# Row-max pass of both attention phases: causal and window masks moved from TensorE accumulation to a fused VectorE add-and-max

A Trainium2 kernel in raw Bass, reviewed for correctness before it was run.

## The reference

~~~python
import jax, jax.numpy as jnp
from jax import lax
import numpy as np
D_MODEL = 1024
BATCH = 1
SEQ = 2048
DEPTH = 2
N_MIXERS = 3
HEAD_DIM = 64
N_HEADS = D_MODEL // HEAD_DIM
MIX_WIDTH = N_HEADS * HEAD_DIM
Q_BLOCK = 128
ROPE_THETA = 10000.0
NEG_INF = -1e30
PLE_DIM = 256
MAX_POS_OFFSET = 4096
DEEPNORM_ALPHA = (2 * DEPTH) ** 0.25
DEEPNORM_BETA = (8 * DEPTH) ** -0.25
LN_EPS = 1e-5
RMS_EPS = 1e-6
SWA_WINDOW = 128
SWA_KV_HEADS = 4
SWA_GROUP = N_HEADS // SWA_KV_HEADS
SWA_KV = SWA_KV_HEADS * HEAD_DIM
SWA_IN = MIX_WIDTH + 2 * SWA_KV + MIX_WIDTH
MLA_Q_LORA = 384
MLA_KV_LORA = 256
MLA_NOPE = 64
MLA_ROPE = 32
MLA_V = 64
MLA_IN = MLA_Q_LORA + MLA_KV_LORA + MLA_ROPE + MIX_WIDTH
NSA_KV_GROUPS = 4
NSA_GROUP = N_HEADS // NSA_KV_GROUPS
NSA_KV = NSA_KV_GROUPS * HEAD_DIM
CMP_BLOCK = 32
CMP_STRIDE = 16
SEL_BLOCK = 64
N_SEL = 8
SEL_Q_BLOCK = 32
SEL_FORCE = 1e9
NSA_WINDOW = 512
PHI_HIDDEN = 256
NSA_IN = MIX_WIDTH + 6 * NSA_KV + 3 * N_HEADS + MIX_WIDTH
kernel_name = 'hybrid_swa_mla_nsa_deepnorm'
def _layernorm(x, g, b):
    xf = x.astype(jnp.float32)
    mu = xf.mean(-1, keepdims=True)
    var = jnp.square(xf - mu).mean(-1, keepdims=True)
    return ((xf - mu) * lax.rsqrt(var + LN_EPS) * g + b).astype(x.dtype)
def _rmsnorm(x, g):
    xf = x.astype(jnp.float32)
    return (xf * lax.rsqrt(jnp.mean(xf * xf, -1, keepdims=True) + RMS_EPS) * g).astype(x.dtype)
def _rope(x, pos):
    half = x.shape[-1] // 2
    inv = ROPE_THETA ** (-jnp.arange(half, dtype=jnp.float32) / half)
    ang = pos.astype(jnp.float32)[..., None] * inv
    cos = jnp.cos(ang)[:, :, None, :]
    sin = jnp.sin(ang)[:, :, None, :]
    x1 = x[..., :half].astype(jnp.float32)
    x2 = x[..., half:].astype(jnp.float32)
    return jnp.concatenate([x1 * cos - x2 * sin, x2 * cos + x1 * sin], -1).astype(x.dtype)
def _banded_gqa(q, k, v, window, sinks):
    B, S, G, R, D = q.shape
    nb = S // Q_BLOCK
    n_prev = -(-(window - 1) // Q_BLOCK)
    span = (n_prev + 1) * Q_BLOCK
    pad = n_prev * Q_BLOCK
    kp = jnp.pad(k, ((0, 0), (pad, 0), (0, 0), (0, 0)))
    vp = jnp.pad(v, ((0, 0), (pad, 0), (0, 0), (0, 0)))
    qb = q.reshape(B, nb, Q_BLOCK, G, R, D).transpose(1, 0, 2, 3, 4, 5)
    scale = D ** -0.5
    def blk(args):
        b, qblk = args
        start = b * Q_BLOCK
        kb = lax.dynamic_slice_in_dim(kp, start, span, axis=1)
        vb = lax.dynamic_slice_in_dim(vp, start, span, axis=1)
        t = start + jnp.arange(Q_BLOCK)
        j = start - pad + jnp.arange(span)
        mask = (j[None, :] <= t[:, None]) & (j[None, :] > t[:, None] - window) & (j[None, :] >= 0)
        s = jnp.einsum('bqgrd,bkgd->bgrqk', qblk, kb).astype(jnp.float32) * scale
        s = jnp.where(mask, s, NEG_INF)
        if sinks is None:
            pr = jax.nn.softmax(s, axis=-1)
        else:
            snk = jnp.broadcast_to(sinks.astype(jnp.float32).reshape(1, G, R, 1, 1), s.shape[:-1] + (1,))
            pr = jax.nn.softmax(jnp.concatenate([s, snk], -1), axis=-1)[..., :-1]
        return jnp.einsum('bgrqk,bkgd->bqgrd', pr.astype(vb.dtype), vb)
    ob = lax.map(blk, (jnp.arange(nb), qb))
    return ob.transpose(1, 0, 2, 3, 4, 5).reshape(B, S, G, R, D)
def _mla_attention(q_nope, q_rope, k_nope, k_rope, v):
    B, S, H, Dn = q_nope.shape
    Dr = q_rope.shape[-1]
    nb = S // Q_BLOCK
    scale = (Dn + Dr) ** -0.5
    qn = q_nope.reshape(B, nb, Q_BLOCK, H, Dn).transpose(1, 0, 2, 3, 4)
    qr = q_rope.reshape(B, nb, Q_BLOCK, H, Dr).transpose(1, 0, 2, 3, 4)
    kpos = jnp.arange(S)
    def blk(args):
        b, qnb, qrb = args
        t = b * Q_BLOCK + jnp.arange(Q_BLOCK)
        s = (jnp.einsum('bqhd,bkhd->bhqk', qnb, k_nope)
             + jnp.einsum('bqhd,bkd->bhqk', qrb, k_rope)).astype(jnp.float32) * scale
        pr = jax.nn.softmax(jnp.where(kpos[None, :] <= t[:, None], s, NEG_INF), axis=-1)
        return jnp.einsum('bhqk,bkhd->bqhd', pr.astype(v.dtype), v)
    ob = lax.map(blk, (jnp.arange(nb), qn, qr))
    return ob.transpose(1, 0, 2, 3, 4).reshape(B, S, H, v.shape[-1])
def _selected_attention(q, k, v, sel):
    B, S, G, R, D = q.shape
    K = sel.shape[-1]
    n_blk = S // SEL_BLOCK
    nq = S // SEL_Q_BLOCK
    scale = D ** -0.5
    kb = k.reshape(B, n_blk, SEL_BLOCK, G, D).transpose(0, 3, 1, 2, 4)
    vb = v.reshape(B, n_blk, SEL_BLOCK, G, D).transpose(0, 3, 1, 2, 4)
    qb = q.reshape(B, nq, SEL_Q_BLOCK, G, R, D).transpose(1, 0, 2, 3, 4, 5)
    ib = sel.reshape(B, G, nq, SEL_Q_BLOCK, K).transpose(2, 0, 1, 3, 4)
    gather = jax.vmap(jax.vmap(lambda blocks, ids: blocks[ids]))
    offs = jnp.arange(SEL_BLOCK)
    def blk(args):
        b, qblk, iblk = args
        t = b * SEL_Q_BLOCK + jnp.arange(SEL_Q_BLOCK)
        kg = gather(kb, iblk).reshape(B, G, SEL_Q_BLOCK, K * SEL_BLOCK, D)
        vg = gather(vb, iblk).reshape(B, G, SEL_Q_BLOCK, K * SEL_BLOCK, D)
        kpos = (iblk[..., None] * SEL_BLOCK + offs).reshape(B, G, SEL_Q_BLOCK, K * SEL_BLOCK)
        mask = (kpos <= t[None, None, :, None])[:, :, None]
        s = jnp.einsum('bqgrd,bgqkd->bgrqk', qblk, kg).astype(jnp.float32) * scale
        pr = jax.nn.softmax(jnp.where(mask, s, NEG_INF), axis=-1)
        return jnp.einsum('bgrqk,bgqkd->bqgrd', pr.astype(vg.dtype), vg)
    ob = lax.map(blk, (jnp.arange(nq), qb, ib))
    return ob.transpose(1, 0, 2, 3, 4, 5).reshape(B, S, G, R, D)
def _mixer_swa(h, positions, w_in, sinks):
    B, S, _ = h.shape
    proj = h @ w_in
    q, k, v, z = jnp.split(proj, [MIX_WIDTH, MIX_WIDTH + SWA_KV, MIX_WIDTH + 2 * SWA_KV], axis=-1)
    q = _rope(q.reshape(B, S, N_HEADS, HEAD_DIM), positions).reshape(B, S, SWA_KV_HEADS, SWA_GROUP, HEAD_DIM)
    k = _rope(k.reshape(B, S, SWA_KV_HEADS, HEAD_DIM), positions)
    v = v.reshape(B, S, SWA_KV_HEADS, HEAD_DIM)
    o = _banded_gqa(q, k, v, SWA_WINDOW, sinks).reshape(B, S, MIX_WIDTH)
    return o * jax.nn.silu(z)
def _mixer_mla(h, positions, w_in, q_norm, kv_norm, w_uq, w_ukv):
    B, S, _ = h.shape
    proj = h @ w_in
    cq, ckv, kr, z = jnp.split(proj, [MLA_Q_LORA, MLA_Q_LORA + MLA_KV_LORA,
                                      MLA_Q_LORA + MLA_KV_LORA + MLA_ROPE], axis=-1)
    q = (_rmsnorm(cq, q_norm) @ w_uq).reshape(B, S, N_HEADS, MLA_NOPE + MLA_ROPE)
    q_nope = q[..., :MLA_NOPE]
    q_rope = _rope(q[..., MLA_NOPE:], positions)
    kv = (_rmsnorm(ckv, kv_norm) @ w_ukv).reshape(B, S, N_HEADS, MLA_NOPE + MLA_V)
    k_nope = kv[..., :MLA_NOPE]
    v = kv[..., MLA_NOPE:]
    k_rope = _rope(kr[:, :, None, :], positions)[:, :, 0, :]
    o = _mla_attention(q_nope, q_rope, k_nope, k_rope, v).reshape(B, S, MIX_WIDTH)
    return o * jax.nn.silu(z)
def _mixer_nsa(h, positions, w_in, cmp_pos, phi_k1, phi_k2, phi_v1, phi_v2):
    B, S, _ = h.shape
    G, R, D = NSA_KV_GROUPS, NSA_GROUP, HEAD_DIM
    proj = h @ w_in
    cuts = np.cumsum([MIX_WIDTH] + [NSA_KV] * 6 + [3 * N_HEADS]).tolist()
    q, k_c, v_c, k_s, v_s, k_w, v_w, gl, z = jnp.split(proj, cuts, axis=-1)
    q = _rope(q.reshape(B, S, N_HEADS, D), positions).reshape(B, S, G, R, D)
    scale = D ** -0.5
    t_idx = jnp.arange(S)
    n_cmp = (S - CMP_BLOCK) // CMP_STRIDE + 1
    tok = jnp.arange(n_cmp)[:, None] * CMP_STRIDE + jnp.arange(CMP_BLOCK)[None, :]
    def compress(t, w1, w2):
        blocks = t.reshape(B, S, G, D)[:, tok] + cmp_pos[:, None, :]
        flat = blocks.transpose(0, 1, 3, 2, 4).reshape(B, n_cmp, G, CMP_BLOCK * D)
        return jax.nn.silu(flat @ w1) @ w2
    blk_end = tok[:, -1]
    kc = _rope(compress(k_c, phi_k1, phi_k2), positions[:, blk_end])
    vc = compress(v_c, phi_v1, phi_v2)
    cmask = blk_end[None, :] <= t_idx[:, None]
    sc = jnp.einsum('bsgrd,bngd->bgrsn', q, kc).astype(jnp.float32) * scale
    pc = jnp.where(cmask, jax.nn.softmax(jnp.where(cmask, sc, NEG_INF), axis=-1), 0.0)
    o_cmp = jnp.einsum('bgrsn,bngd->bsgrd', pc.astype(vc.dtype), vc)
    n_blk = S // SEL_BLOCK
    n_top = min(N_SEL, n_blk)
    j = jnp.arange(n_blk)
    cstart = tok[:, 0]
    overlap = ((cstart[:, None] < (j[None, :] + 1) * SEL_BLOCK)
               & (cstart[:, None] + CMP_BLOCK > j[None, :] * SEL_BLOCK)).astype(jnp.float32)
    imp = jnp.einsum('bgrsn,nj->bgsj', pc, overlap)
    cur = (t_idx // SEL_BLOCK)[:, None]
    forced = (j[None, :] == 0) | (j[None, :] == cur) | (j[None, :] == cur - 1)
    score = jnp.where(forced, SEL_FORCE, jnp.where(j[None, :] <= cur, imp, -SEL_FORCE))
    _, sel = lax.top_k(score, n_top)
    ks = _rope(k_s.reshape(B, S, G, D), positions)
    o_slc = _selected_attention(q, ks, v_s.reshape(B, S, G, D), sel)
    kw = _rope(k_w.reshape(B, S, G, D), positions)
    o_win = _banded_gqa(q, kw, v_w.reshape(B, S, G, D), NSA_WINDOW, None)
    g = jax.nn.sigmoid(gl.astype(jnp.float32)).astype(h.dtype).reshape(B, S, 3, G, R, 1)
    o = g[:, :, 0] * o_cmp + g[:, :, 1] * o_slc + g[:, :, 2] * o_win
    return o.reshape(B, S, MIX_WIDTH) * jax.nn.silu(z)
def setup_inputs(seed: int = 0) -> dict:
    key = jax.random.key(seed)
    ks = list(jax.random.split(key, 40))
    def nrm(shape, scale):
        return jax.random.normal(ks.pop(), shape, jnp.float32) * scale
    def gain(shape):
        return 1.0 + nrm(shape, 0.02)
    x = nrm((BATCH, SEQ, D_MODEL), 1.0)
    p = nrm((DEPTH, BATCH, SEQ, PLE_DIM), 1.0)
    positions = (jax.random.randint(ks.pop(), (BATCH, 1), 0, MAX_POS_OFFSET, dtype=jnp.int32)
                 + jnp.arange(SEQ, dtype=jnp.int32)[None, :]).astype(jnp.int32)
    return {
        'x': x,
        'p': p,
        'positions': positions,
        'w_out': nrm((DEPTH, MIX_WIDTH, D_MODEL), MIX_WIDTH ** -0.5 * DEEPNORM_BETA),
        'ln_g': gain((DEPTH, D_MODEL)),
        'ln_b': nrm((DEPTH, D_MODEL), 0.02),
        'pe_gate': nrm((DEPTH, D_MODEL, D_MODEL), D_MODEL ** -0.5),
        'pe_proj': nrm((DEPTH, PLE_DIM, D_MODEL), PLE_DIM ** -0.5),
        'l0_w_in': nrm((D_MODEL, SWA_IN), D_MODEL ** -0.5),
        'l0_sinks': nrm((N_HEADS,), 0.5),
        'l1_w_in': nrm((D_MODEL, MLA_IN), D_MODEL ** -0.5),
        'l1_q_norm': gain((MLA_Q_LORA,)),
        'l1_kv_norm': gain((MLA_KV_LORA,)),
        'l1_w_uq': nrm((MLA_Q_LORA, N_HEADS * (MLA_NOPE + MLA_ROPE)), MLA_Q_LORA ** -0.5),
        'l1_w_ukv': nrm((MLA_KV_LORA, N_HEADS * (MLA_NOPE + MLA_V)), MLA_KV_LORA ** -0.5),
        'l2_w_in': nrm((D_MODEL, NSA_IN), D_MODEL ** -0.5),
        'l2_cmp_pos': nrm((CMP_BLOCK, HEAD_DIM), 0.1),
        'l2_phi_k1': nrm((CMP_BLOCK * HEAD_DIM, PHI_HIDDEN), (CMP_BLOCK * HEAD_DIM) ** -0.5),
        'l2_phi_k2': nrm((PHI_HIDDEN, HEAD_DIM), PHI_HIDDEN ** -0.5),
        'l2_phi_v1': nrm((CMP_BLOCK * HEAD_DIM, PHI_HIDDEN), (CMP_BLOCK * HEAD_DIM) ** -0.5),
        'l2_phi_v2': nrm((PHI_HIDDEN, HEAD_DIM), PHI_HIDDEN ** -0.5),
        'l3_w_in': nrm((D_MODEL, SWA_IN), D_MODEL ** -0.5),
        'l3_sinks': nrm((N_HEADS,), 0.5),
    }
def reference(x, p, positions, w_out, ln_g, ln_b, pe_gate, pe_proj,
              l0_w_in, l0_sinks,
              l1_w_in, l1_q_norm, l1_kv_norm, l1_w_uq, l1_w_ukv,
              l2_w_in, l2_cmp_pos, l2_phi_k1, l2_phi_k2, l2_phi_v1, l2_phi_v2,
              l3_w_in, l3_sinks):
    mixers = (_mixer_swa, _mixer_mla, _mixer_nsa)
    layer_params = (
        (l0_w_in, l0_sinks),
        (l1_w_in, l1_q_norm, l1_kv_norm, l1_w_uq, l1_w_ukv),
        (l2_w_in, l2_cmp_pos, l2_phi_k1, l2_phi_k2, l2_phi_v1, l2_phi_v2),
        (l3_w_in, l3_sinks),
    )
    for i in range(DEPTH):
        y = mixers[i % N_MIXERS](x, positions, *layer_params[i]) @ w_out[i]
        x = _layernorm(DEEPNORM_ALPHA * x + y, ln_g[i], ln_b[i])
        x = x + jax.nn.sigmoid(x @ pe_gate[i]) * (p[i] @ pe_proj[i])
    return x
_drawn_inputs = setup_inputs
def setup_inputs(seed=0):
    import zlib
    import numpy as np
    out = dict(_drawn_inputs(seed))
    spreads = {}
    factors = {'l0_sinks': 8.0, 'l1_q_norm': 8.0, 'l1_kv_norm': 8.0, 'l1_w_uq': 3.231}
    for name, (base, spread) in spreads.items():
        noise = np.random.default_rng([zlib.crc32(name.encode()), seed]).standard_normal(out[name].shape)
        drawn = base * np.exp(spread * noise) if base else spread * noise
        out[name] = __import__('jax').numpy.asarray(drawn.astype(out[name].dtype))
    for name, factor in factors.items():
        out[name] = (out[name] * factor).astype(out[name].dtype)
    return out
~~~

## The kernel before

This version passed the check below.

Parts that the change does not touch are left out, as marked.

~~~python
import numpy as np
import concourse.bass as bass
from concourse import mybir
from concourse.alu_op_type import AluOpType as ALU
ACT = mybir.ActivationFunctionType
AX = mybir.AxisListType
F32 = mybir.dt.float32
F32R = mybir.dt.float32r
BF16 = mybir.dt.bfloat16
I32 = mybir.dt.int32
P = 128
D_MODEL = 1024
SEQ = 2048
DEPTH = 2
HEADS = 16
HEAD_DIM = 64
KV_HEADS = 4
GROUP = HEADS // KV_HEADS
Q_LORA = 384
KV_LORA = 256
ROPE = 32
NOPE = 64
PLE = 256
ALPHA = (2 * DEPTH) ** 0.25
LN_EPS = 1e-5
RMS_EPS = 1e-6
THETA = 10000.0
TC = 512
NTC = SEQ // TC
NB = SEQ // P
KD = D_MODEL // P
BIG = -1e30
TAB_STEPS = 10
SWA_SCALE = HEAD_DIM ** -0.5
MLA_SCALE = (NOPE + ROPE) ** -0.5
def wait(eng, sem, value):
    if isinstance(value, int) and value <= 0:
        return
    eng.wait_ge(sem, value)
def repeat(eng, count, body, last_apart=False):
    body(0)
    end = count - 1 if last_apart and count > 1 else count
    if end == 2:
        body(1)
    elif end > 2:
        with eng.Fori(1, end) as i:
            body(i)
    if end < count:
        body(end)
def bcast(row, n):
    return row.partition_broadcast(n)
def tile_of(parts, i, tok):
    return (parts[:, i, tok] if isinstance(i, int) else parts[:, bass.ds(i, 1), tok].rearrange(
        "p o t -> p (o t)")).bitcast(F32)
class Scope:
# ... lines 56 to 58 left out
    def close(self):
        for sem in self.sems:
            self.nc.gpsimd.sem_clear(sem)
            self.nc.release_semaphore(sem)
    def sb(self, name, shape, dt=F32):
        return self.ctx.enter_context(self.nc.sbuf_tensor(f"{self.name}_{name}", shape, dt))
    def ps(self, name, shape, dt=F32):
        return self.ctx.enter_context(self.nc.psum_tensor(f"{self.name}_{name}", shape, dt))
    def sem(self, name):
        sem = self.nc.alloc_semaphore(f"{self.name}_{name}")
        if not name.split("_")[-1].startswith("stored"):
            self.sems.append(sem)
        return sem
def fill_constants(pool, consts, filled):
    n = 0
    for name, value in (("ident", 0.0), ("ident_b", 0.0), ("ones", 1.0), ("causal_t", 0.0), ("prev_t", 0.0),
                        ("causal_q", 0.0), ("window_q", 0.0)):
        pool.memset(consts[name][:], value).then_inc(filled, 1)
        n += 1
    pool.wait_ge(filled, n)
    def select(tile, op, fill, step, pattern):
        pool.affine_select(out=tile, in_=tile, compare_op=op, fill=fill, base=0, pattern=pattern,
                           channel_multiplier=step)
    for name in ("ident", "ident_b"):
        select(consts[name][:], ALU.not_equal, 1.0, 1, [[-1, P]])
    select(consts["causal_t"][:], ALU.is_ge, BIG, -1, [[0, GROUP], [1, P]])
    select(consts["prev_t"][:], ALU.is_gt, BIG, 1, [[0, GROUP], [-1, P]])
    select(consts["causal_q"][:], ALU.is_ge, BIG, 1, [[-1, P]])
    select(consts["window_q"][:, 0:P], ALU.is_gt, BIG, -1, [[1, P]])
    select(consts["window_q"][:, P:2 * P], ALU.is_ge, BIG, 1, [[-1, P]])
def gemm_phase(nc, consts, name, xs, w, segments, tables=None, v=None, prep=None, stats=None, key_rope=None,
               constants=False):
    from contextlib import ExitStack
    with ExitStack() as ctx:
        s = Scope(nc, ctx, name)
        pairs = sum(n for _, n, _ in segments)
        kinds = {kind for kind, _, _ in segments}
        kcs = [xs[0][1], xs[-1][1]]
        small = kcs[0] < KD
        hi, lo, pieces = [], [], []
        for x, (src, kc, _) in enumerate(xs):
            hi.append(s.sb(f"xh{x}", [P, kc, SEQ], F32R))
            lo.append(s.sb(f"xl{x}", [P, kc, SEQ], F32R))
            width = 2 if kc % 2 == 0 else 1
            pieces += [(x, t, k, width) for t in range(NTC) for k in range(0, kc, width)]
        pieces.sort(key=lambda p: (p[1], -p[0], p[2]))
        need = [[max(n for n, p in enumerate(pieces) if p[1] == t and p[0] == x) + 1 for t in range(NTC)]
                for x in range(len(xs))]
        need = [need[0], need[-1]]
# ... lines 108 to 438 left out
        def _(act):
# ... lines 440 to 444 left out
            if prep and prep["kind"] != "divide":
                act.wait_ge(fold_root, 1)
                act.activation(work[1][:], work[1][:], ACT.Sqrt).then_inc(fold_steps, 1)
                act.wait_ge(gain_in, 16 if bias is None else 32)
            split_w(0, 0)
            if prep:
# ... lines 451 to 544 left out
        def _(dve):
# ... lines 546 to 604 left out
            if prep and prep["kind"] != "divide":
                dve.wait_ge(gain_in, 16 if bias is None else 32)
            split_w(0, 0)
            if prep:
# ... lines 609 to 741 left out
        def _(pe):
            def body(i):
# ... lines 744 to 746 left out
                for b, t in order:
# ... lines 748 to 751 left out
                    for k in range(kcs[b]):
# ... lines 753 to 759 left out
                        last = nc.tensor.matmul(banks[b][t][:], w_lo[b][:, at], hi[b][:, k, tok],
                                                start=False, stop=(k == kcs[b] - 1))
                    last.then_inc(product, 1)
            repeat(pe, pairs, body)
            if v:
                pe.wait_ge(v_w_lo, 2 if shared else 1)
                for n, (h, blk) in enumerate(v_items):
# ... lines 767 to 772 left out
                    for k in range(kc_v):
# ... lines 774 to 776 left out
                        last = nc.tensor.matmul(out, lo[0][:, k, tok], wv_hi[:, at],
                                                start=False, stop=(k == kc_v - 1))
                    last.then_inc(v_prod, 1)
            if stats:
                pe.wait_ge(bank_free[0], 4 * pairs)
                for n, (r, t) in enumerate(row_items):
# ... lines 783 to 788 left out
                    nc.tensor.matmul(banks[0][n % 4][0:1, :], consts["ones"][:, 0:1],
                                     sums[r][:, t * TC:(t + 1) * TC], start=True, stop=True).then_inc(row_sum, 1)
        @block.gpsimd
        def _(pool):
# ... lines 793 to 874 left out
            if v:
# ... lines 876 to 879 left out
                op.then_inc(v_filled, 1)
def chain_phase(nc, consts, name, cfg):
    from contextlib import ExitStack
    with ExitStack() as ctx:
# ... lines 884 to 1246 left out
        def _(pe):
            def tile(n):
# ... lines 1249 to 1263 left out
                for k in range(kc):
                    if nq == 1 and (k0 + k) % 2 == 0 and (kind == "proj" or n == first[j]):
                        pe.wait_ge(x_lo, piece_at[j, (k0 + k) // 2] + 1)
                    if kind == "v":
                        at, mine = slice(k * TC, (k + 1) * TC), slice(x["at"] * P, (x["at"] + 1) * P)
# ... lines 1269 to 1275 left out
                    last = nc.tensor.matmul(bank, wl[:, at], xh[:, k0 + k * nq, :], start=False, stop=(k == kc - 1))
                last.then_inc(product, 1)
            def layer_sums(q):
                pe.wait_ge(s_added, KD * (q + 1))
# ... lines 1280 to 1480 left out
        def _(dve):
# ... lines 1482 to 1612 left out
            def variance(q):
# ... lines 1614 to 1616 left out
                dve.wait_ge(var_step, 2 * q + 1)
                vec.tensor_scalar(var[:], var[:], 0.0, None, ALU.max).then_inc(var_step, 1)
                dve.wait_ge(var_step, 2 * q + 2)
                vec.tensor_scalar(var[:], var[:], eps, None, ALU.add).then_inc(var_ok, 1)
# ... lines 1621 to 1623 left out
            def angles(part, q):
# ... lines 1625 to 1641 left out
                if part == 2:
# ... lines 1643 to 1646 left out
                    if q:
                        dve.wait_ge(tab_done, q)
                    vec.tensor_scalar(arg_sin, rest, 3.1415925, -3.1415925, ALU.min, ALU.max).then_inc(tab_step, 1)
                    dve.wait_ge(tab_step, base + 9)
                if part == 3:
# ... lines 1652 to 1764 left out
def attention_phase(nc, consts, name, cfg):
    from contextlib import ExitStack
    with ExitStack() as ctx:
# ... lines 1768 to 1771 left out
        blocks = qw // P
        lag, nbuf, nscore = (3, 6, 3) if long else (2, 5, 2)
        den_lag, store_lag = (lag + 3, lag + 5) if long else (lag, lag + 3)
        small, n_gate = 3, 3 if long else 5
        kr = rows + 1
        deep = [3 if n == 0 else 2 for n in range(2)]
        here = cfg["here"]
        q_tiles = [[here["q"] if here and n == b == 0 else s.sb(f"q{n}{b}", [r, qw], F32R) for b in range(deep[n])]
                   for n, r in enumerate(cfg["q_rows"])]
        k_tiles = [[here["k"] if here and n == b == 0 else s.sb(f"k{n}{b}", [r, kw], F32R) for b in range(deep[n])]
                   for n, r in enumerate(cfg["k_rows"])]
        q_max, k_ones = cfg["q_max"], cfg["k_ones"]
        vals = [s.sb(f"v{b}", [P, vb, P if long else 2 * P], F32R) for b in range(2)]
        prob = [s.sb(f"p{b}", [P, TC]) for b in range(nbuf)]
        p_hi = [s.sb(f"ph{b}", [P, TC], F32R) for b in range(nbuf)]
        p_lo = [s.sb(f"pl{b}", [P, TC], F32R) for b in range(nbuf)]
        n_mx = cfg["max_cols"]
        mx, m_all = s.sb("mx", [P, n_mx]), s.sb("m_all", [P, blocks])
        m_t = s.sb("m_t", [blocks, P], F32R)
        if long:
            o_low = [s.sb(f"o_low{b}", [HEAD_DIM, TC]) for b in range(2)]
            o_sum = [s.sb(f"o_sum{b}", [HEAD_DIM, TC]) for b in range(2)]
            n_den = units * cfg["q_cols"] // P
            den_cols, den_t = s.sb("den_cols", [P, n_den]), s.sb("den_t", [P, n_den // P, P])
            den_turned, den_copied, dens_stored = s.sem("den_turned"), s.sem("den_copied"), s.sem("dens_stored")
        else:
            den_row = [s.sb(f"den_row{b}", [1, TC]) for b in range(small)]
        gate = [s.sb(f"gate{b}", [HEAD_DIM, TC]) for b in range(n_gate)]
        o_out = [s.sb(f"o_out{b}", [HEAD_DIM, TC]) for b in range(small)]
        if long:
            acc = [s.sb(f"acc{b}", [P, TC]) for b in range(2)]
        if sinks is not None:
            sink_q, sink_t = s.sb("sink_q", [P, GROUP]), s.sb("sink_t", [blocks, 1])
            sink_e = s.sb("sink_e", [blocks, P])
            sink_in, sink_e_ok, sink_e_stored = s.sem("sink_in"), s.sem("sink_e_ok"), s.sem("sink_e_stored")
        score = [s.ps(f"score{b}", [P, TC]) for b in range(nscore)]
        mx_w = cfg["max_width"]
        mx_ps = [s.ps(f"mx{b}", [P, mx_w]) for b in range(2)]
        o_ps = [s.ps(f"o{b}", [P, TC]) for b in range(2)]
        acc_ps = s.ps("acc", [P, TC]) if long else None
# ... lines 1812 to 1815 left out
        stored, den_stored = ([s.sem(f"{n}{b}") for b in range(small)] for n in ("stored", "den_stored"))
        (const_ok, scores, probs, p_lo_ok, acc_init, summed, weighed, mx_prod, mx_done, m_done, m_turned,
         m_t_ok, low_ok, sum_ok, den_ok, row_ok, gated) = (s.sem(n) for n in (
             "const_ok", "scores", "probs", "p_lo_ok", "acc_init", "summed", "weighed", "mx_prod", "mx_done",
             "m_done", "m_turned", "m_t_ok", "low_ok", "sum_ok", "den_ok", "row_ok", "gated"))
        q_copied = s.sem("q_copied")
# ... lines 1822 to 1824 left out
        total = len(flat)
        ends = [max(g for g in range(total) if flat[g][0] == u) + 1 for u in range(units)]
        begins = [0] + ends[:-1]
        chunk_of, chunks = [], []
        for g, (u, k, st) in enumerate(flat):
            if st["first"]:
                chunks.append((u, st["chunk"]))
            chunk_of.append(len(chunks) - 1)
        last_of = [max(g for g in range(total) if chunk_of[g] == c) for c in range(len(chunks))]
        closes = dict((g, c) for c, g in enumerate(last_of))
        def whole(st):
            return st["off"] == 0
        def adds_of(g):
            st = flat[g][2]
            if not long or st["first"]:
                return 0
            return 2 if st["last"] and not whole(st) else 1
        adds = [0]
        for g in range(total):
            adds.append(adds[-1] + adds_of(g))
        ni = [len(x) for x in items]
        item0 = [sum(ni[v % kinds] for v in range(u)) for u in range(units + 1)]
        def share(kind, todo, k0, k1, n0=0):
            sizes = [TC - st["off"] for st in steps[kind]][k0:k1 + 1]
            wide = [x["groups"] * x["width"] for x in todo]
# ... lines 1850 to 1885 left out
        def _(sp):
# ... lines 1887 to 1928 left out
            if long:
                sp.wait_ge(dens_stored, 16)
            if sinks is not None:
                sp.wait_ge(sink_e_stored, 16 * units)
        @block.tensor
        def _(pe):
            def mm(out, lhs, rhs, start, stop):
                return nc.tensor.matmul(out, lhs, rhs, start=start, stop=stop)
            def item(u, n):
                x = items[u % kinds][n]
                bank = mx_ps[n % len(mx_ps)]
                q, k = q_tiles[0][u % 3], k_tiles[0][u % 3]
                if n == 0:
                    pe.wait_ge(ld_a[u % 3], 16 * cfg["n_load_a"] * (u // 3 + 1))
                if n < len(mx_ps):
                    if u:
                        pe.wait_ge(m_t_ok, last_turn[u - 1] + 1)
                else:
                    if lead and u == 0 and n == lead["items"]:
                        pe.wait_ge(m_t_ok, 1)
                    pe.wait_ge(mx_done, item0[u] + n - len(mx_ps) + 1)
                r = cfg["max_rows"]
                for q0, k0, width, mask, col in x["products"]:
                    last = mm(bank[:, col:col + width], q[0:r, q0:q0 + P], k[0:r, k0:k0 + width], True, mask is None)
                    if mask is not None:
                        mt, m0, mw = mask
                        last = mm(bank[:, col + m0:col + m0 + mw], consts["ident_b"][:],
                                  consts[mt][:, 2 * P - mw:2 * P] if mt == "window_q" else consts[mt][:],
                                  False, True)
                last.then_inc(mx_prod, 1)
            def turn(e):
                _, b0, b1 = turns[e]
                pe.wait_ge(m_done, e + 1)
                nc.tensor.transpose(mx_ps[0][0:b1 - b0, 0:P], m_all[:, b0:b1], consts["ident"][:]).then_inc(m_turned, 1)
            def scored(g):
                u, k, st = flat[g]
                if k == 0:
                    pe.wait_ge(ld_b[u % 2], 16 * cfg["n_load_b"] * (u // 2 + 1))
                    pe.wait_ge(*row_landed(0 if lead and u == 0 else last_turn[u]))
                    if not long:
                        pe.wait_ge(q_copied, u + 1)
                if lead and u == 0 and st["first"] and st["chunk"] * (TC // P) == lead["blocks"]:
                    pe.wait_ge(*row_landed(1))
                if g >= nscore:
                    pe.wait_ge(probs, g - nscore + 1)
                    if long and flat[g - nscore][2]["first"]:
                        pe.wait_ge(acc_init, chunk_of[g - nscore] + 1)
# ... lines 1976 to 1978 left out
                for j, (nk, nq, n_rows) in enumerate(cfg["passes"]):
                    if j == len(cfg["passes"]) - 1 and st["mask"]:
                        w = cfg["mask_width"]
                        mm(bank[:, off:off + w], consts["ident_b"][:], consts[st["mask"]][:].rearrange(
                            "p j q -> p (j q)")[:, 0:w], False, False)
                    last = mm(out, k_tiles[nk][u % deep[nk]][0:n_rows, kb:kb + P],
                              cfg["q_view"](q_tiles[nq][u % deep[nq]][0:n_rows, :], st["chunk"], off),
                              j == 0, j == len(cfg["passes"]) - 1)
                last.then_inc(scores, 1)
            def weigh(g):
                u, k, st = flat[g]
# ... lines 1990 to 1996 left out
                out, high, low = o_ps[c % 2][:, off:TC], p_hi[g % nbuf][:, off:TC], p_lo[g % nbuf][:, off:TC]
                mm(out, v, high, st["first"], False)
                if not long:
                    mm(out, vals[u % 2][:, st["v"], P:2 * P], high, False, False)
                pe.wait_ge(p_lo_ok, g + 1)
                mm(out, v, low, False, st["last"]).then_inc(weighed, 1)
            def denominator(c):
                pe.wait_ge(summed, adds[last_of[c] + 1])
                pe.wait_ge(sum_ok, c + 1)
                for j in range(TC // P):
                    last = mm(o_ps[c % 2][:, j:j + 1], acc[c % 2][:, j * P:(j + 1) * P], consts["ones"][:, 0:1], True, True)
                last.then_inc(den_ok, 1)
            def turn_denominators():
                pe.wait_ge(row_ok, len(chunks))
                for b in range(n_den // P):
                    op = nc.tensor.transpose(score[b][:, 0:P], den_cols[:, b * P:(b + 1) * P], consts["ident"][:])
                op.then_inc(den_turned, 1)
            for n in range(lead["items"] if lead else ni[0]):
# ... lines 2015 to 2104 left out
                        max_row(e)
                if long and g - lag - 1 in closes:
                    low_half(closes[g - lag - 1])
                if g - den_lag - 1 in closes:
                    denominators(closes[g - den_lag - 1])
                if g - store_lag in closes:
                    store(closes[g - store_lag])
            if long:
                store_denominators()
        @block.vector
        def _(dve):
            vec = nc.vector
            def item(u, n):
                x = items[u % kinds][n]
                dve.wait_ge(mx_prod, item0[u] + n + 1)
                if n == 0 and u:
                    dve.wait_ge(m_done, last_turn[u - 1] + 1)
                src = mx_ps[n % len(mx_ps)][:].rearrange("p (j k) -> p j k", k=x["stride"])[:, 0:x["groups"], 0:x["width"]]
                vec.tensor_reduce(mx[:].rearrange("p (j n) -> p j n", j=x["groups"])[:, :, x["col"]], src,
                                  AX.X, ALU.max).then_inc(mx_done, 1)
            def gather(e):
                u, b0, b1 = turns[e]
                dve.wait_ge(mx_done, item0[u] + (lead["items"] if lead and e == 0 else ni[u % kinds]))
                if e:
                    dve.wait_ge(m_turned, e)
                if sinks is None:
                    for col, per, out in cfg["gather"]:
                        if not b0 <= out < b1:
                            continue
                        op = vec.tensor_reduce(m_all[:, out:out + 4],
                                               mx[:, col:col + 4 * per].rearrange("p (i k) -> p i k", k=per),
                                               AX.X, ALU.max)
                else:
                    dve.wait_ge(sink_in, 16 * (1 + GROUP) * (u // 2 + 1))
                    op = vec.scalar_tensor_tensor(
                        m_all[:].rearrange("p (j n) -> p j n", j=GROUP),
                        sink_q[:].rearrange("p (j x) -> p j x", x=1).broadcast_to([P, GROUP, blocks // GROUP]),
                        1.0 / scale, mx[:].rearrange("p (j n) -> p j n", j=GROUP), ALU.mult, ALU.max)
                op.then_inc(m_done, 1)
            def negate(e):
                u, b0, b1 = turns[e]
                dve.wait_ge(m_turned, e + 1)
                if e:
                    dve.wait_ge(*row_landed(e - 1))
                    if sinks is not None:
                        dve.wait_ge(sink_e_ok, u)
                vec.tensor_scalar(m_t[0:b1 - b0, :], mx_ps[0][0:b1 - b0, 0:P], -1.0, None, ALU.mult).then_inc(m_t_ok, 1)
            def add(g):
# ... lines 2153 to 2162 left out
                into = acc_ps
                if st["last"]:
                    into = acc[c % 2]
                    if c >= 2:
# ... lines 2167 to 2226 left out
                    pool.wait_ge(probs, g + 1)
                    if g >= nbuf:
                        pool.wait_ge(weighed, g - nbuf + 1)
                    pool.tensor_tensor(p_lo[b][:, off:TC], prob[b][:, off:TC], p_hi[b][:, off:TC].bitcast(F32),
                                       ALU.subtract).then_inc(p_lo_ok, 1)
                if long and g - lag - 2 in closes:
                    out_gate(closes[g - lag - 2])
def swa_config(q, k, v, gates, out, dens, sinks, sink_exps, next_loads):
    half_b = NB // 2
    steps, items = [], []
    for b in range(2):
        st, it = [], []
        for c in range(half_b):
            own = c + b
            blks = ([(own - 1, "prev_t")] if own > 0 else []) + [(own, "causal_t")]
            for n, (kb, mask) in enumerate(blks):
                st.append(dict(chunk=c, k=kb, v=kb, off=0, mask=mask, first=n == 0, last=n == len(blks) - 1))
            width = P * len(blks)
            it.append(dict(products=[(j * half_b * P + c * P, blks[0][0] * P, width, ("window_q", 0, width), j * 2 * P)
                                     for j in range(GROUP)],
                           stride=2 * P, groups=GROUP, width=width, col=c))
        steps.append(st)
        items.append(it)
    def tok(b):
        return (half_b * b - b) * P, (half_b + b) * P
    def queries(u, tile, n_rows):
        g, b = divmod(u, 2)
        src = q[g].rearrange("a s (r j) t -> (a s r) j t", j=GROUP)
        return (tile[0:n_rows, :].rearrange("r (j t) -> r j t", j=GROUP),
                src[0:n_rows, :, b * half_b * P:(b + 1) * half_b * P])
    def keys(u, tile, part, row=0):
        g, b = divmod(u, 2)
        t0, n = tok(b)
        src = k[0].rearrange("a s (r g) t -> g a (s r) t", g=KV_HEADS)
        return tile[row:row + HEAD_DIM, 0:n], src[g, part, :, t0:t0 + n]
    def load_a(u, q_tile, k_tile):
        yield queries(u, q_tile, P)
# ... lines 2264 to 2270 left out
    def heads(x, u, c):
        g, b = divmod(u, 2)
        t0 = (b * half_b + c) * P
        return x.rearrange("(g j d) t -> g d j t", j=GROUP, d=HEAD_DIM)[g, :, :, t0:t0 + P]
    def den_rows(u, c):
        g, b = divmod(u, 2)
        t0 = (b * half_b + c) * P
        return dens.rearrange("(g o j) t -> g o j t", o=1, j=GROUP)[g, :, :, t0:t0 + P]
    return dict(rows=HEAD_DIM, q_cols=SEQ * GROUP // 2, k_cols=(half_b + 1) * P, v_blocks=half_b + 1,
                scale=SWA_SCALE, units=2 * KV_HEADS, here=None, lead=None, next_loads=next_loads, steps=steps, items=items, sinks=sinks,
                max_cols=half_b * GROUP, max_width=2 * TC, items_to=8, long=False,
                q_rows=(P, HEAD_DIM + 1), k_rows=(P, HEAD_DIM + 1), q_max=1, k_ones=1, max_rows=P,
                passes=((0, 0, P), (1, 1, HEAD_DIM + 1)),
                mask_width=TC, load_a=load_a, load_b=load_b, n_load_a=3, n_load_b=2,
                gate=lambda tile: tile[:].rearrange("d (j t) -> d j t", j=GROUP),
                gate_src=lambda u, c: gates[u // 2, u % 2 * half_b + c], dst=lambda u, c: heads(out, u, c),
                q_view=lambda tile, c, off: tile.rearrange("r (j t) -> r j t", j=GROUP)[:, :, c * P:(c + 1) * P],
                split=lambda bank: bank.rearrange("p (j t) -> p j t", j=GROUP),
                max_row=lambda row: row.rearrange("o (n t) -> o n t", t=P),
                row=lambda tile: tile[:].rearrange("o (j t) -> o j t", j=GROUP), den_dst=den_rows,
                sink_dst=lambda u: sink_exps.rearrange("(g j) (n t) -> g j n t", j=GROUP, t=P)[
                    u // 2, :, u % 2 * half_b:(u % 2 + 1) * half_b])
def mla_config(q_nope, q_rope, k_nope, k_rope, v, gates, out, dens, next_loads, here):
    steps, items, gather = [], [], []
    for c in range(NTC):
        order = list(range(4 * c, 4 * c + 4)) + list(range(4 * c))
        for n, kb in enumerate(order):
            off = max(0, kb - 4 * c) * P
            steps.append(dict(chunk=c, k=kb, v=kb, off=off, mask="causal_t" if kb >= 4 * c else None,
                              first=n == 0, last=n == len(order) - 1))
        gather.append((len(items), c + 1, 4 * c))
        for i in range(4 * c, 4 * c + 4):
            for kc in range(c + 1):
                width = TC if kc < c else (i % 4 + 1) * P
                mask = ("causal_q", width - P, P) if kc == c else None
                items.append(dict(products=[(i * P, kc * TC, width, mask, 0)], stride=TC, groups=1,
                                  width=width, col=len(items)))
    def load(u, q_tile, k_tile, part):
        half = ROPE // 2
        qr = q_rope[part].rearrange("s l (h r) t -> s (l h) r t", r=half)
        yield q_tile[0:NOPE, :], q_nope[part].rearrange("l (h d) t -> (l h) d t", d=NOPE)[u]
        for s in range(2):
            yield q_tile[NOPE + s * half:NOPE + (s + 1) * half, :], qr[s, u]
        yield k_tile[0:NOPE, :], k_nope[part].rearrange("l (h d) t -> (l h) d t", d=NOPE)[u]
        yield k_tile[NOPE:NOPE + ROPE, :], k_rope[part]
    def load_a(u, q_tile, k_tile):
        yield from load(u, q_tile, k_tile, 0)
    def first_loads(sp):
        for dst, src in load_a(0, here["q"], here["k"]):
            sp.dma_start(dst.bitcast(F32), src).then_inc(here["loaded"], 16)
    def load_b(u, q_tile, k_tile, vals):
        yield from load(u, q_tile, k_tile, 1)
        half_heads = HEADS // 2
        yield vals[:], v[u // half_heads].rearrange("p n (h d) -> h p n d", d=P)[u % half_heads]
    def rows_of(x, u, c):
        return x.rearrange("(h d) t -> h d t", d=HEAD_DIM)[u, :, c * TC:(c + 1) * TC]
    return dict(rows=NOPE + ROPE, q_cols=SEQ, k_cols=SEQ, v_blocks=NB, scale=MLA_SCALE, units=HEADS,
                lead=dict(items=12, blocks=NB // 2, slots=7), here=here, first_loads=first_loads, next_loads=next_loads,
                steps=[steps], items=[items], sinks=None, max_cols=len(items),
                max_width=TC, items_to=32, long=True, mask_width=P,
                q_rows=(NOPE + ROPE + 1, NOPE + ROPE), k_rows=(NOPE + ROPE + 1, NOPE + ROPE), q_max=0, k_ones=0,
                max_rows=NOPE + ROPE, passes=((0, 0, NOPE + ROPE + 1), (0, 1, NOPE + ROPE), (1, 0, NOPE + ROPE)),
                load_a=load_a, load_b=load_b, n_load_a=5, n_load_b=6, gather=gather,
                gate=lambda tile: tile[:], gate_src=lambda u, c: rows_of(gates, u, c),
                dst=lambda u, c: rows_of(out, u, c),
                q_view=lambda tile, c, off: tile[:, c * TC + off:(c + 1) * TC], split=lambda bank: bank,
                max_row=lambda row: row.rearrange("o (n t) -> o n t", t=P),
                dens_dst=dens.rearrange("h (n q) -> (h n) q", q=P).rearrange("(b p) q -> p b q", p=P))
def build(nc, a, out):
    from contextlib import ExitStack
    ctx = ExitStack()
    with ctx:
        def dram(name, shape, dt=F32):
            return nc.dram_tensor(f"scratch_{name}", shape, dt, kind="Internal").ap()
        def parts(name, shape):
            return [dram(f"{name}_hi", shape), dram(f"{name}_lo", shape)]
        consts = {}
        for n, shape, dt in (("ident", [P, P], F32), ("ident_b", [P, P], BF16), ("ones", [P, P], F32),
                             ("causal_t", [P, GROUP, P], BF16), ("prev_t", [P, GROUP, P], BF16),
                             ("causal_q", [P, P], BF16), ("window_q", [P, 2 * P], BF16)):
            consts[n] = ctx.enter_context(nc.sbuf_tensor(f"const_{n}", shape, dt))
        def spread(rows):
            n, t = rows.shape
            cols = n * t // P
            return rows.rearrange("n (q c) -> (n q) c", c=cols)
        def early_loads(layer, scope, raw, w_raw):
            early = dict(raw=raw, w_raw=w_raw, x_in=[scope.sem(f"x_in{layer}{b}") for b in range(8)],
                         w_in=[scope.sem(f"w_in{layer}{b}") for b in range(3)])
            def loads(sp):
                pieces = a[f"p{layer}"].rearrange("(k p) t -> p k t", p=P)
                for n in range(NTC):
                    sp.dma_start(early["raw"][:, 2 * n:2 * n + 2, :], pieces[:, :, n * TC:(n + 1) * TC]
                                 ).then_inc(early["x_in"][n], 16)
                for g in range(2):
                    sp.dma_start(early["w_raw"][g][:].rearrange("p (i c) -> p i c", i=4),
                                 a[f"pe_proj{layer}"][4 * g:4 * g + 4].rearrange("i p c -> p i c")
                                 ).then_inc(early["w_in"][g], 16)
                sp.dma_start(early["w_raw"][2][:], a[f"w_out{layer}_0"][0]).then_inc(early["w_in"][2], 16)
            return early, loads
        def close_layer(layer, x, attn, sources, dst, early, latent=None):
            inv = dram(f"inv{layer}", [HEADS, SEQ])
            chain_phase(nc, consts, f"end{layer}", dict(
                o=attn, x=x, dst=dst, proj=dram(f"proj{layer}", [D_MODEL, SEQ]),
                summed=dram(f"sum{layer}", [D_MODEL, SEQ]), inv=inv, inv_spread=spread(inv),
                dens=[spread(d) for d in sources], early=early,
                w_gate=a[f"pe_gate{layer}"], w_out=[a[f"w_out{layer}_{b}"] for b in range(2)],
                gain=a[f"ln_g{layer}"], bias=a[f"ln_b{layer}"], latent=latent))
        q0, k0 = dram("q0", [KV_HEADS, 2, 2, P, SEQ]), dram("k0", [1, 2, 2, P, SEQ])
        q0_parts, k0_parts = ([x.rearrange("g a s p t -> a s g p t")[part] for part in range(2)] for x in (q0, k0))
        v0 = dram("v0", [KV_HEADS, P, NB, 2 * P])
        z0 = dram("z0", [KV_HEADS, NB, HEAD_DIM, GROUP, P])
        o0, x1 = dram("o0", [D_MODEL, SEQ]), dram("x1", [D_MODEL, SEQ])
        den0, sink_exps = dram("den0", [HEADS, SEQ]), dram("sink_exps", [HEADS, SEQ])
        gemm_phase(nc, consts, "in0", [(a["x"], KD, True)], [a["w_in0_0"], a["w_in0_1"]],
                   [("silu", 2, dict(dst=z0[0:2])), ("rope", 4, dict(dst=q0_parts)),
                    ("rope", 1, dict(dst=k0_parts)),
                    ("silu", 2, dict(dst=z0[2:4]))],
                   tables=dict(positions=a["positions"], freq=a["freq0"], at=1), v=(a["w_v0"], KV_HEADS * HEAD_DIM, v0), constants=True)
        scope = Scope(nc, ctx, "early")
        raw, w_raw = scope.sb("raw", [P, KD, TC]), [scope.sb(f"wraw{b}", [P, KD * P]) for b in range(3)]
        (early0, loads0), (early1, loads1) = (early_loads(layer, scope, raw, w_raw) for layer in range(DEPTH))
        attention_phase(nc, consts, "swa", swa_config(q0, k0, v0, z0, o0, den0, a["sinks"], sink_exps, loads0))
        here = dict(q=scope.sb("q", [NOPE + ROPE + 1, SEQ], F32R), k=scope.sb("k", [NOPE + ROPE + 1, SEQ], F32R),
                    loaded=scope.sem("loaded"))
        c1, z1, o1, den1 = dram("c1", [Q_LORA + KV_LORA, SEQ]), dram("z1", [D_MODEL, SEQ]), dram("o1", [D_MODEL, SEQ]), \
# ... lines 2396 to 2399 left out
        mla = mla_config(qn, qr, kn, kr, v1, z1, o1, den1, loads1, here)
        close_layer(0, a["x"], o0, [den0, sink_exps], x1, early0, dict(
            w=[a["w_in1_0"], a["w_in1_1"]], order=[0, 1, 2, 4, 5] + list(range(6, 6 + KD)) + [3],
            tiles=nq + nkv + KD + 1, rows=[0] * nq + [1] * nkv, c=c1, z=z1, positions=a["positions"],
            freq=a["freq1"], sign=a["sign"], tables=[dram(n, [P, SEQ]) for n in ("mla_cos", "mla_sin")],
            w_uq=[a["w_uq_0"], a["w_uq_1"]], w_uk=[a["w_uk_0"], a["w_uk_1"]], w_uv=a["w_uv"], q_gain=a["q_norm"],
            kv_gain=a["kv_norm"], q_nope=qn, q_rope=qr, k_rope=kr, k_nope=kn, v=v1, first_loads=mla["first_loads"]))
        attention_phase(nc, consts, "mla", mla)
        close_layer(1, x1, o1, [den1], out, early1)
def column_tiles(w, order=None):
# ... lines 2410 to 2412 left out
def lay_out(x, p, positions, w_out, ln_g, ln_b, pe_gate, pe_proj, l0_w_in, l0_sinks, l1_w_in, l1_q_norm,
# ... lines 2414 to 2423 left out
    for layer in range(DEPTH):
# ... lines 2425 to 2428 left out
        a[f"p{layer}"] = np.ascontiguousarray(p[layer, 0].T)
    def rotary(first, heads, dim, stride=None, by_row=False):
        stride, half = stride or dim, dim // 2
        per = P // half
# ... lines 2433 to 2459 left out
def kernel(x, p, positions, w_out, ln_g, ln_b, pe_gate, pe_proj, l0_w_in, l0_sinks, l1_w_in, l1_q_norm,
# ... lines 2461 to 2467 left out
    ins = {n[3:]: nc.dram_tensor(n, v.shape, mybir.dt.from_np(v.dtype), kind="ExternalInput").ap()
           for n, v in arrays.items()}
    out = nc.dram_tensor("out_t", (D_MODEL, SEQ), F32, kind="ExternalOutput").ap()
# ... lines 2471 to 2474 left out
~~~

## The change

The row-max pass used to add its mask with a second matmul (`ident_b` times the mask) accumulated into the score bank, and VectorE then reduced the bank. The change drops that matmul, so TensorE issues one product per piece. VectorE adds the bf16 mask and takes the running maximum in one `tensor_tensor_reduce` per group, with the elementwise result going to a scratch tile `masked`. `causal_q` is widened to `TC` columns, zeros followed by the triangle, so its last `width` columns serve any masked item.

~~~diff
--- before.py
+++ after.py
@@ -32,8 +32,9 @@
 BIG = -1e30
 TAB_STEPS = 10
 SWA_SCALE = HEAD_DIM ** -0.5
 MLA_SCALE = (NOPE + ROPE) ** -0.5
+LOWEST = -3.0e38
 def wait(eng, sem, value):
     if isinstance(value, int) and value <= 0:
         return
     eng.wait_ge(sem, value)
@@ -82,9 +83,9 @@
     for name in ("ident", "ident_b"):
         select(consts[name][:], ALU.not_equal, 1.0, 1, [[-1, P]])
     select(consts["causal_t"][:], ALU.is_ge, BIG, -1, [[0, GROUP], [1, P]])
     select(consts["prev_t"][:], ALU.is_gt, BIG, 1, [[0, GROUP], [-1, P]])
-    select(consts["causal_q"][:], ALU.is_ge, BIG, 1, [[-1, P]])
+    select(consts["causal_q"][:, TC - P:TC], ALU.is_ge, BIG, 1, [[-1, P]])
     select(consts["window_q"][:, 0:P], ALU.is_gt, BIG, -1, [[1, P]])
     select(consts["window_q"][:, P:2 * P], ALU.is_ge, BIG, 1, [[-1, P]])
 def gemm_phase(nc, consts, name, xs, w, segments, tables=None, v=None, prep=None, stats=None, key_rope=None,
                constants=False):
@@ -1786,8 +1787,9 @@
         p_hi = [s.sb(f"ph{b}", [P, TC], F32R) for b in range(nbuf)]
         p_lo = [s.sb(f"pl{b}", [P, TC], F32R) for b in range(nbuf)]
         n_mx = cfg["max_cols"]
         mx, m_all = s.sb("mx", [P, n_mx]), s.sb("m_all", [P, blocks])
+        masked = s.sb("masked", [P, TC if long else 2 * P])
         m_t = s.sb("m_t", [blocks, P], F32R)
         if long:
             o_low = [s.sb(f"o_low{b}", [HEAD_DIM, TC]) for b in range(2)]
             o_sum = [s.sb(f"o_sum{b}", [HEAD_DIM, TC]) for b in range(2)]
@@ -1948,14 +1950,9 @@
                         pe.wait_ge(m_t_ok, 1)
                     pe.wait_ge(mx_done, item0[u] + n - len(mx_ps) + 1)
                 r = cfg["max_rows"]
                 for q0, k0, width, mask, col in x["products"]:
-                    last = mm(bank[:, col:col + width], q[0:r, q0:q0 + P], k[0:r, k0:k0 + width], True, mask is None)
-                    if mask is not None:
-                        mt, m0, mw = mask
-                        last = mm(bank[:, col + m0:col + m0 + mw], consts["ident_b"][:],
-                                  consts[mt][:, 2 * P - mw:2 * P] if mt == "window_q" else consts[mt][:],
-                                  False, True)
+                    last = mm(bank[:, col:col + width], q[0:r, q0:q0 + P], k[0:r, k0:k0 + width], True, True)
                 last.then_inc(mx_prod, 1)
             def turn(e):
                 _, b0, b1 = turns[e]
                 pe.wait_ge(m_done, e + 1)
@@ -2119,10 +2116,19 @@
                 dve.wait_ge(mx_prod, item0[u] + n + 1)
                 if n == 0 and u:
                     dve.wait_ge(m_done, last_turn[u - 1] + 1)
                 src = mx_ps[n % len(mx_ps)][:].rearrange("p (j k) -> p j k", k=x["stride"])[:, 0:x["groups"], 0:x["width"]]
-                vec.tensor_reduce(mx[:].rearrange("p (j n) -> p j n", j=x["groups"])[:, :, x["col"]], src,
-                                  AX.X, ALU.max).then_inc(mx_done, 1)
+                out = mx[:].rearrange("p (j n) -> p j n", j=x["groups"])[:, :, x["col"]:x["col"] + 1]
+                mask = x["products"][0][3]
+                if mask is None:
+                    op = vec.tensor_reduce(out[:, :, 0], src, AX.X, ALU.max)
+                else:
+                    mt = consts[mask]
+                    for j in range(x["groups"]):
+                        op = vec.tensor_tensor_reduce(masked[:, 0:x["width"]], src[:, j, :],
+                                                      mt[:, mt.shape[1] - x["width"]:mt.shape[1]], 1.0, LOWEST,
+                                                      ALU.add, ALU.max, out[:, j, :])
+                op.then_inc(mx_done, 1)
             def gather(e):
                 u, b0, b1 = turns[e]
                 dve.wait_ge(mx_done, item0[u] + (lead["items"] if lead and e == 0 else ni[u % kinds]))
                 if e:
@@ -2241,9 +2247,9 @@
             blks = ([(own - 1, "prev_t")] if own > 0 else []) + [(own, "causal_t")]
             for n, (kb, mask) in enumerate(blks):
                 st.append(dict(chunk=c, k=kb, v=kb, off=0, mask=mask, first=n == 0, last=n == len(blks) - 1))
             width = P * len(blks)
-            it.append(dict(products=[(j * half_b * P + c * P, blks[0][0] * P, width, ("window_q", 0, width), j * 2 * P)
+            it.append(dict(products=[(j * half_b * P + c * P, blks[0][0] * P, width, "window_q", j * 2 * P)
                                      for j in range(GROUP)],
                            stride=2 * P, groups=GROUP, width=width, col=c))
         steps.append(st)
         items.append(it)
@@ -2301,9 +2307,9 @@
         gather.append((len(items), c + 1, 4 * c))
         for i in range(4 * c, 4 * c + 4):
             for kc in range(c + 1):
                 width = TC if kc < c else (i % 4 + 1) * P
-                mask = ("causal_q", width - P, P) if kc == c else None
+                mask = "causal_q" if kc == c else None
                 items.append(dict(products=[(i * P, kc * TC, width, mask, 0)], stride=TC, groups=1,
                                   width=width, col=len(items)))
     def load(u, q_tile, k_tile, part):
         half = ROPE // 2
@@ -2346,9 +2352,9 @@
             return [dram(f"{name}_hi", shape), dram(f"{name}_lo", shape)]
         consts = {}
         for n, shape, dt in (("ident", [P, P], F32), ("ident_b", [P, P], BF16), ("ones", [P, P], F32),
                              ("causal_t", [P, GROUP, P], BF16), ("prev_t", [P, GROUP, P], BF16),
-                             ("causal_q", [P, P], BF16), ("window_q", [P, 2 * P], BF16)):
+                             ("causal_q", [P, TC], BF16), ("window_q", [P, 2 * P], BF16)):
             consts[n] = ctx.enter_context(nc.sbuf_tensor(f"const_{n}", shape, dt))
         def spread(rows):
             n, t = rows.shape
             cols = n * t // P
~~~

## The check

The check is the build for the chip, then a run in the instruction-level simulator with its race detector on. The run must end, and the outputs must be finite and agree with the reference within bounds. The ways it can end:

A. it passes
B. a data race: two accesses to the same memory (SBUF, PSUM or DRAM) that nothing orders, a PSUM bank conflict among them
C. a semaphore race: a wait that different increments can meet, or an increment or clear that is not ordered with a wait and can change what the wait sees
D. deadlock or hang: instructions wait on each other for ever, whether the build finds the cycle, the simulator stops, or the run times out
E. NaN or inf turns up in an output or on the way
F. wrong values: finite, but they differ from the reference by more than the check allows
G. a read of memory that was never written or still holds another tile's data, or an access out of bounds
H. the build refuses the kernel: no space, an operand or instruction that the hardware rules do not allow, or a check of the builder such as low-precision accumulation
I. the chip stops the program with an error

## The review, before the run

**Scratch tile `masked` (least trusted).** Only VectorE writes it and nothing reads it. In SWA, one item issues four back-to-back `tensor_tensor_reduce` calls into `masked[:, 0:x["width"]]` with no wait between them. The next item waits only on `mx_prod`, and that chain guarantees item n-1, not item n. These are therefore write-after-write pairs on one in-order engine, with no semaphore.

The kernel does guard same-engine read-after-write (`var_step`, `mx_done` before `gather`). The Trainium skill's VectorE page measures staleness for reads, not for overlapping writes. No value depends on the scratch, so the only danger is a detector that counts same-queue write pairs as unordered. The wait on `m_done` at `n == 0` does not settle that: it is already implied by `mx_prod`, `m_t_ok`, `m_turned` and `m_done`.

**`mx_done` counts.** There is still one increment per item, now on the last of four ops. `gather` for MLA already signals `m_done` only on the last of several reductions, and TensorE reads all their outputs. Completion in order on VectorE is thus accepted in the version that passed. TensorE's wait for `item0[u] + n - len(mx_ps) + 1` still covers every read of the bank.

**PSUM.** Every product is now `start=True, stop=True`, with no accumulation left to disturb. SWA columns are `j * 2 * P` with width at most 256, so no product crosses a 512-column bank. For the first block (`own == 0`) width is 128, and `src` reads only `0:x["width"]`, so no unwritten column is read. Each fused op has one PSUM input and one SBUF input, which VectorE allows. Bank totals are unchanged at eight in each phase.

**Mask contents.** `pool.memset(consts[name][:], value)` zeroes all 512 columns of `causal_q`. The select writes only `TC - P:TC`. For width 128, 256, 384 or 512 the last `width` columns are zeros followed by the triangle, equal to the old offset `width - P`. `window_q` at width 128 takes columns 128:256, as before. MLA items with `kc < c` keep the plain reduction.

**Constants read by VectorE.** They are filled in the first phase. Attention already read them on TensorE in a later phase, and phases reuse SBUF, so the phase boundary must order all engines.

**Shapes.** `out` is `[P, groups, 1]`, so `out[:, j, :]` is `[P, 1]` and `out[:, :, 0]` is `[P, groups]` as before. SWA writes column `j*8 + c` of 32. MLA has one group and 40 columns.

**Numerics.** The score plus -1e30 stays finite. `LOWEST` = -3.0e38 lies inside fp32 and below any masked score. Every row has an unmasked diagonal, and the maximum equals the old one up to rounding. The maximum only stabilises the softmax, whose scores are still masked separately in `scored`.

**SBUF space.** SWA, per partition:
- q 5×16384, k 5×4608, values 2×9216.
- probabilities 15×2048, gates 5×2048, outputs 3×2048, `den_row` 3×2048.
- small tiles about 1.3 KB, early tiles 28672, constants 4096.

This comes to about 210,700 bytes before the change. The change adds 768 + 1024, giving about 212,500. The skill's SBUF page leaves about 208 KiB (212,992) usable, so it fits by about half a kilobyte unless omitted lines allocate more. MLA is near 198,100. The `gemm_phase` and `chain_phase` totals are not visible, and each carries 768 bytes more.

**Builder.** The argument order of `tensor_tensor_reduce` (scale, start value, two ops, accumulator) and mixed fp32/bf16 inputs look plausible but are new here. A refusal is possible.

The doubts left are the unsynchronised scratch writes and the space margin. Neither changes a value, and an in-order engine orders writes to a sink.

Chances: A 58%, B 21%, C 1%, D 2%, E 1%, F 3%, G 1%, H 12%, I 1%.

Forecast: A.

## The result

The version failed with a data race.

~~~text
RaceCondition: Single-core race (core 0)
WRITE(swa_masked) without proper synchronization with prior op WRITE(swa_masked) which is DVE instruction #249, but this WRITE is only synchronized with DVE instructions through #248.
Prior Instruction I-5158 : DVE TENSOR_TENSOR_REDUCE_ADD_MAX wait:S[swa_mx_prod]>=1 out=[dt.float32@swa_masked_set:[[256, 128], [1, 128]], dt.float32@swa_mx_set:[[32, 128], [1, 1]]] in=[dt.float32@swa_mx0_set:[[1024, 128], [1, 128]], dt.bfloat16@const_window_q_set+128:[[256, 128], [1, 128]], -300000000000000000000000000000000000000, 1] isa_opcode=174 verify=True op_name=TENSOR_TENSOR_REDUCE_ADD_MAX rd1_en=True subdim=0 shape=CustomDveShape.TTSS imm2=0.0 row=1 perf_max=0 stateful=False 
Current Instruction I-5159 : DVE TENSOR_TENSOR_REDUCE_ADD_MAX out=[dt.float32@swa_masked_set:[[256, 128], [1, 128]], dt.float32@swa_mx_set+8:[[32, 128], [1, 1]]] in=[dt.float32@swa_mx0_set+256:[[1024, 128], [1, 128]], dt.bfloat16@const_window_q_set+128:[[256, 128], [1, 128]], -300000000000000000000000000000000000000, 1] isa_opcode=174 verify=True op_name=TENSOR_TENSOR_REDUCE_ADD_MAX rd1_en=True subdim=0 shape=CustomDveShape.TTSS imm2=0.0 row=1 perf_max=0 stateful=False 
~~~

## The repair

A later version passed the same check. Against the failing version:

~~~diff
--- before.py
+++ after.py
@@ -1782,19 +1782,18 @@
         k_tiles = [[here["k"] if here and n == b == 0 else s.sb(f"k{n}{b}", [r, kw], F32R) for b in range(deep[n])]
                    for n, r in enumerate(cfg["k_rows"])]
         q_max, k_ones = cfg["q_max"], cfg["k_ones"]
         vals = [s.sb(f"v{b}", [P, vb, P if long else 2 * P], F32R) for b in range(2)]
         prob = [s.sb(f"p{b}", [P, TC]) for b in range(nbuf)]
         p_hi = [s.sb(f"ph{b}", [P, TC], F32R) for b in range(nbuf)]
         p_lo = [s.sb(f"pl{b}", [P, TC], F32R) for b in range(nbuf)]
         n_mx = cfg["max_cols"]
         mx, m_all = s.sb("mx", [P, n_mx]), s.sb("m_all", [P, blocks])
-        masked = s.sb("masked", [P, TC if long else 2 * P])
         m_t = s.sb("m_t", [blocks, P], F32R)
         if long:
             o_low = [s.sb(f"o_low{b}", [HEAD_DIM, TC]) for b in range(2)]
             o_sum = [s.sb(f"o_sum{b}", [HEAD_DIM, TC]) for b in range(2)]
             n_den = units * cfg["q_cols"] // P
             den_cols, den_t = s.sb("den_cols", [P, n_den]), s.sb("den_t", [P, n_den // P, P])
             den_turned, den_copied, dens_stored = s.sem("den_turned"), s.sem("den_copied"), s.sem("dens_stored")
         else:
             den_row = [s.sb(f"den_row{b}", [1, TC]) for b in range(small)]
@@ -2118,19 +2117,19 @@
                     dve.wait_ge(m_done, last_turn[u - 1] + 1)
                 src = mx_ps[n % len(mx_ps)][:].rearrange("p (j k) -> p j k", k=x["stride"])[:, 0:x["groups"], 0:x["width"]]
                 out = mx[:].rearrange("p (j n) -> p j n", j=x["groups"])[:, :, x["col"]:x["col"] + 1]
                 mask = x["products"][0][3]
                 if mask is None:
                     op = vec.tensor_reduce(out[:, :, 0], src, AX.X, ALU.max)
                 else:
                     mt = consts[mask]
                     for j in range(x["groups"]):
-                        op = vec.tensor_tensor_reduce(masked[:, 0:x["width"]], src[:, j, :],
+                        op = vec.tensor_tensor_reduce(src[:, j, :], src[:, j, :],
                                                       mt[:, mt.shape[1] - x["width"]:mt.shape[1]], 1.0, LOWEST,
                                                       ALU.add, ALU.max, out[:, j, :])
                 op.then_inc(mx_done, 1)
             def gather(e):
                 u, b0, b1 = turns[e]
                 dve.wait_ge(mx_done, item0[u] + (lead["items"] if lead and e == 0 else ni[u % kinds]))
                 if e:
                     dve.wait_ge(m_turned, e)
                 if sinks is None:
~~~

## Which parts matter

Each of these was run through the same check:

- only the part of the repair at lines 2127 to 2127 (from `op = vec.tensor_tensor_reduce(masked[:, 0:x["width"]], src[:, j, :],`) of the failing version: passed the check

## Why

**The fault.** The change gives VectorE one scratch tile per attention phase, `masked = s.sb("masked", [P, TC if long else 2 * P])`. In `item`, the loop `for j in range(x["groups"])` writes it on every trip: `op = vec.tensor_tensor_reduce(masked[:, 0:x["width"]], src[:, j, :], ...`. The destination does not depend on `j`. In SWA `groups=GROUP` is 4, so one item issues four writes to the same bytes. The only increment, `op.then_inc(mx_done, 1)`, comes after the loop, and nothing inside the loop waits.

**The message, counted out.**
- I-5158 waits for `swa_mx_prod` >= 1. The code waits for `item0[u] + n + 1`, which is 1 only for unit 0, item 0. Its accumulator goes to `swa_mx` offset 0, so it is trip j=0.
- I-5159 carries no wait. Its accumulator goes to `swa_mx_set+8`. With 32 columns in 4 groups of 8, that is column 0 of group 1, so it is trip j=1. Its input starts at 256, which is `j * 2 * P`.
- Both write 128 columns of `swa_masked` from its start, since the first block has `own == 0` and width 128.

The first write is DVE instruction #249. The second is known to be ordered only after instructions through #248. Here the detector did not take issue order on VectorE as ordering two overlapping writes: it asked for synchronisation through #249, and nothing between the two calls waits for #249 to complete. The message reports one pair.

**Further pairs, not run.** Waiting between the four trips alone would not obviously have been enough. Before TensorE produces item n+1 of an SWA unit it waits for `mx_done` of at most `item0[u] + n`, which covers items through n-1. The first write of item n+1 therefore has no wait in the printed code that covers item n's last write to `masked`. In MLA, with one group, the first four items are all masked and would repeat this.

**The repair.** The line that matters is the call itself, now `vec.tensor_tensor_reduce(src[:, j, :], src[:, j, :], ...`. Run alone, it passed the check. The elementwise result goes back over the scores in PSUM:
- Within an item, trip j writes columns starting at `j * 256`, at most 256 wide, so the four writes are disjoint.
- Consecutive items use different tiles, `mx_ps[n % len(mx_ps)]`.
- Item n+2 of the same unit uses item n's tile again only after TensorE has waited for `mx_done` of `item0[u] + n + 1`. VectorE then waits for TensorE's `mx_prod`.
- Across units TensorE waits for `m_t_ok`. That follows `m_turned`, then `m_done`, which `gather` raises after waiting for all the unit's `mx_done`.

One increment on the last of four ops serves TensorE's wait for all four, as the passing run shows. No printed line reads the raw scores after the reduction, and the next products overwrite the columns they use with `start=True`.

This is a cure, not a silencing: the unordered overlapping writes are gone, and reuse hangs on semaphores that were already there. Deleting the `masked` allocation only frees SBUF and has nothing to do with the race. The mask widening, `LOWEST` and the dropped mask matmul are unchanged in the passing version.

**Not settled.** Which instruction is #248, and how the second write came to be ordered after it, is not shown. A scratch with one slot per `j` and two sets for alternate items would order the writes by the same argument, but in SWA it takes 8192 bytes per partition in place of 1024, and the review's count leaves only about half a kilobyte; it was not run.

## On a chip

Probably only the checker objects: in the code nothing reads `masked`, and the maxima go to separate columns of `mx`, so the order of the overlapping writes cannot reach an output. This rests on the code; the Trainium skill's VectorE page measures stale same-engine reads after writes but gives no measurement for write after write.

## The review in hindsight

The review named the cause and then chose another letter. It put `masked` first, noted four back-to-back calls "with no wait between them", and saw that the chain between items does not cover the previous item. B got 21%.

The step that went wrong is the close: "Neither changes a value, and an in-order engine orders writes to a sink." Two things were assumed there. One is that a race must affect a value to fail, although the check runs a race detector whatever the values. The other is that issue order on one engine counts as ordering.

The precedent in the `mx_done` paragraph was sound for the count it was used for, but it does not reach the scratch. The review cited `gather`, where several reductions share one `m_done`. Those write `m_all[:, out:out+4]` at a different `out` each time, so those under one `m_done` do not overlap. They show that one increment can cover earlier ops for another engine's wait. They say nothing about two writes to the same bytes.

The visible code points the other way. `fill_constants` waits on `filled` before it rewrites the same tiles on the same engine, and `variance` waits on `var_step` between updates of `var`. Those are also read-after-write cases, so they do not prove the rule, but no printed VectorE line of the version before the change overwrote the same bytes back to back without a wait. TensorE's accumulating matmuls do write the same PSUM bytes back to back, so the observation is about VectorE.

## What to carry to other kernels

When a fused reduction is split into several instructions, look at its throwaway elementwise output as well as its result: a shared scratch tile makes every pair of calls a write-after-write. This race detector reported such a pair on VectorE although nothing reads the tile. Check that each call has its own destination, that any reuse of it is behind a wait or an explicit drain, and, for an in-place write like the PSUM one here, that nothing still needs the input. Before leaning on an earlier unsynchronised pair in the same kernel, check that its writes really overlap.
